# A change to a kernel

A Trainium2 kernel in Tile for eight cores. Each change is traced through the code before it is run; then its result is given, and at the end why.

## The inputs

From the reference program:

~~~python
D_MODEL = 1024
BATCH = 1
SEQ = 256
DEPTH = 2
HEAD_DIM = 64
D_MIX = D_MODEL
CONV_WIDTH = D_MIX // 2
N_CONV_GROUPS = CONV_WIDTH // HEAD_DIM
ATTN_WIDTH = D_MIX - CONV_WIDTH
N_Q_HEADS = ATTN_WIDTH // HEAD_DIM
N_KV_GROUPS = 2
Q_PER_KV = N_Q_HEADS // N_KV_GROUPS
KV_WIDTH = N_KV_GROUPS * HEAD_DIM
N_GATES = 3
CMP_LEN = 32
CMP_STRIDE = 16
CMP_HIDDEN = 256
SLC_LEN = 64
SLC_TOPK = 16
WINDOW = 512
Q_CHUNK = 32
ROPE_THETA = 500000.0
ROPE_DIM = HEAD_DIM // 4
CONV_K = 3
FFN_CONV_K = 3
D_FF = 2816
ALPHA = (2.0 * DEPTH) ** 0.25
BETA = (8.0 * DEPTH) ** -0.25
NEG = -1e30
BIG = 1e9
kernel_name = 'hymba_shortconv_nsa_convffn_deepnorm'
_drawn_inputs = setup_float32
def setup_float32(seed: int = 0) -> dict:
    key = jax.random.key(0)
    ks = jax.random.split(key, 20)
    _, in_cols = _in_split_points()
    nrm = lambda k, shape, s: jax.random.normal(k, shape, jnp.float32) * s
    L = DEPTH
    return {
        'x': nrm(ks[0], (BATCH, SEQ, D_MODEL), 1.0),
        'w_in': nrm(ks[1], (L, D_MODEL, in_cols), D_MODEL ** -0.5),
        'short_conv_w': nrm(ks[2], (L, CONV_K, CONV_WIDTH), CONV_K ** -0.5),
        'cmp_pe': nrm(ks[3], (L, 2, CMP_LEN, HEAD_DIM), 0.02),
        'cmp_w1': nrm(ks[4], (L, 2, CMP_LEN * HEAD_DIM, CMP_HIDDEN), (CMP_LEN * HEAD_DIM) ** -0.5),
        'cmp_b1': nrm(ks[5], (L, 2, CMP_HIDDEN), 0.01),
        'cmp_w2': nrm(ks[6], (L, 2, CMP_HIDDEN, HEAD_DIM), CMP_HIDDEN ** -0.5),
        'cmp_b2': nrm(ks[7], (L, 2, HEAD_DIM), 0.01),
        'head_norm_g': 1.0 + nrm(ks[8], (L, D_MIX), 0.02),
        'w_out': nrm(ks[9], (L, D_MIX, D_MODEL), BETA * D_MIX ** -0.5),
        'ln1_g': 1.0 + nrm(ks[10], (L, D_MODEL), 0.02),
        'ln1_b': nrm(ks[11], (L, D_MODEL), 0.01),
        'w_up': nrm(ks[12], (L, D_MODEL, 2 * D_FF), D_MODEL ** -0.5),
        'ffn_conv_w': nrm(ks[13], (L, FFN_CONV_K, 2 * D_FF), FFN_CONV_K ** -0.5),
        'ffn_conv_b': nrm(ks[14], (L, 2 * D_FF), 0.01),
        'w_down': nrm(ks[15], (L, D_FF, D_MODEL), BETA * D_FF ** -0.5),
        'ln2_g': 1.0 + nrm(ks[16], (L, D_MODEL), 0.02),
        'ln2_b': nrm(ks[17], (L, D_MODEL), 0.01),
    }
def setup_float32(seed=0):
    import zlib
    import numpy as np
    out = dict(_drawn_inputs(seed))
    spreads = {}
    factors = {'cmp_pe': 6.867,
     'cmp_b1': 8.0,
     'cmp_b2': 7.064,
     'head_norm_g': 5.526,
     'ln1_b': 3.385,
     'ffn_conv_b': 8.0,
     'ln2_b': 3.494}
    for name, (base, spread) in spreads.items():
        noise = np.random.default_rng([zlib.crc32(name.encode()), seed]).standard_normal(out[name].shape)
        drawn = base * np.exp(spread * noise) if base else spread * noise
        out[name] = __import__('jax').numpy.asarray(drawn.astype(out[name].dtype))
    for name, factor in factors.items():
        out[name] = (out[name] * factor).astype(out[name].dtype)
    return out
def setup_inputs():
    return {k: jnp.asarray(v).astype(jnp.bfloat16) for k, v in setup_float32(0).items()}
~~~

## The kernel

This version passes the check below. Parts that the changes do not touch are left out, as marked.

~~~python
import numpy as np
import ml_dtypes
from concourse import mybir, bass
BF = ml_dtypes.bfloat16
T, D, L, HD = 256, 1024, 2, 64
FF, FFC = 2816, 352
ALPHA = (2.0 * L) ** 0.25
NEG = -1e30
JOFF = (0, 128, 224)
def input_shard_spec():
    c8 = ("core_a", "core_b", "hbm")
    return {
# ... lines 13 to 16 left out
        "cmp_b1": (None, "core_b", "hbm"),
        "cmp_pe": (None, "core_b", None, None),
    }
def _tables():
    half = 8
    inv = 500000.0 ** (-(np.arange(half, dtype=np.float32) * 2.0 / 16))
# ... lines 23 to 25 left out
    S = np.zeros((128, T), np.float32)
    for base in (0, 64):
        for i in range(16):
            C[base + i] = cos[i % 8]
            S[base + i] = sin[i % 8]
    C1, S1 = C.copy(), S.copy()
    C1[64:], S1[64:] = 1.0, 0.0
    rope = np.stack([np.stack([C, S], 1), np.stack([C1, S1], 1)])
# ... lines 34 to 38 left out
    ident = np.eye(128, dtype=np.float32)
# ... lines 40 to 55 left out
    mats = np.concatenate(
        [inv, ident, 0.5 * ident, ALPHA * ident, 2 * ALPHA * ident, ones, rot, blk, cm, cmp.reshape(128, 128)], 1
    )
    return rope, mats
def kernel(tc, ins, outs):
    nc = tc.nc
    bf, f32 = mybir.dt.bfloat16, mybir.dt.float32
    AF, ALU, AX = mybir.ActivationFunctionType, mybir.AluOpType, mybir.AxisListType
    out = outs[0]
    rope_np, mats_np = _tables()
    rope_d = nc.inline_tensor(rope_np.astype(BF), name="rope_tab")
    mats_d = nc.inline_tensor(mats_np.astype(BF), name="mats_tab")
    rv_np = (np.arange(128)[:, None] >= 31).astype(np.float32)
    rv_d = nc.inline_tensor(rv_np, name="rowvalid_tab")
# ... lines 70 to 75 stand in the diff
        tc.sbuf_pool(name="t", bufs=1) as tp,
        tc.psum_pool(name="psb", bufs=4) as pb,
        tc.psum_pool(name="pss", bufs=4) as ps_,
    ):
        ctr = [0]
        def sb(shape, dt=bf, name=None):
            ctr[0] += 1
            return tp.tile(shape, dt, name=f"{name}_{ctr[0]}", tag=name, bufs=2)
        def big():
            return pb.tile([128, 512], f32, name="big", tag="big")
        def sml():
            return ps_.tile([128, 512], f32, name="sml", tag="sml")
        dma = nc.sync.dma_start
        mats = wp.tile([128, 10, 128], bf, name="mats")
        xt = tp.tile([128, 2, D], bf, name="xt", tag="xt", bufs=1)
        for h in range(2):
            if h == 0:
                nc.scalar.dma_start(out=mats[:, 0:2], in_=mats_d[:, 0:256].rearrange("p (a b) -> p a b", b=128))
            nc.scalar.dma_start(out=xt[:, h, :], in_=ins["x"][0, h * 128:(h + 1) * 128, :])
        invD, ident, identh, identA, ident2A, ones, rot, blk, cmask = (mats[:, i, :] for i in range(9))
        cmpm = mats[:, 9, :].rearrange("p (h c) -> p h c", h=2)
        Win = [wp.tile([128, 8, 579], bf, name=f"win{l}") for l in range(L)]
        W1 = [wp.tile([128, 16, 128], bf, name=f"w1_{l}") for l in range(L)]
        W2 = [wp.tile([128, 2, 2, 128], bf, name=f"w2_{l}") for l in range(L)]
        Wo = [wp.tile([128, 8, 128], bf, name=f"wo{l}") for l in range(L)]
        Wup = [wp.tile([128, 8, 704], bf, name=f"wup{l}") for l in range(L)]
        Wd = [wp.tile([128, 3, D], bf, name=f"wd{l}") for l in range(L)]
        def win_segs(l):
            w = ins["w_in"][l]
            segs = dict(
                q=(0, 64, 1536 + pid * 64),
# ... lines 107 to 109 left out
                vs=(448, 64, 2432 + grp * 64),
                vw=(512, 64, 2688 + grp * 64),
                g=(576, 3, 2816 + pid * 3),
                c=(320, 64, 512 + pid * 64),
                h=(384, 64, 1024 + pid * 64),
                b=(256, 64, pid * 64),
            )
            def one(n):
                d0, m, src = segs[n]
                dma(
                    out=Win[l][:, :, d0:d0 + m],
                    in_=w[:, bass.ds(src, m)].rearrange("(k p) c -> p k c", p=128),
                )
            return one
        def load_w1(l):
            dma(out=W1[l][:], in_=ins["cmp_w1"][l, 0].rearrange("(m p) h -> p m h", p=128))
        def load_w2(l):
            for a_ in range(2):
                dma(out=W2[l][:, a_, :, 0:64], in_=ins["cmp_w2"][l, a_].rearrange("(b p) d -> p b d", p=128))
        def load_wo(l):
            wo = ins["w_out"][l]
            dma(out=Wo[l][0:64], in_=wo[512:1024, :].rearrange("(r p) c -> p r c", p=64))
            dma(out=Wo[l][64:128], in_=wo[0:512, :].rearrange("(r p) c -> p r c", p=64))
        def load_wup(l, v):
            dma(
                out=Wup[l][:, :, v * FFC:(v + 1) * FFC],
                in_=ins["w_up"][l][:, bass.ds(v * FF + pid * FFC, FFC)].rearrange("(k p) c -> p k c", p=128),
            )
        def load_wd(l):
# ... lines 139 to 145 stand in the diff
        b2v = wp.tile([128, L, 64], bf, name="b2v")
        twos = wp.tile([128, 128], bf, name="twos")
        bffn = wp.tile([128, L, 2, FFC], bf, name="bffn")
        rope = wp.tile([128, 2, 2, T], bf, name="rope")
        rv = wp.tile([128, 1], f32, name="rv")
        xo = wp.tile([128, 2, 128], bf, name="xo")
        nc.gpsimd.memset(vrE[:], 0.0)
        nc.gpsimd.memset(b2v[:], 0.0)
        nc.gpsimd.memset(twos[:], 0.0)
        nc.gpsimd.memset(twos[0:1, :], 2.0)
        nc.gpsimd.memset(W2[0][:, :, :, 64:128], 0.0)
        nc.gpsimd.memset(bffn[:], 0.0)
        for l in range(L):
            nc.gpsimd.memset(Wd[l][0:32, 2, :], 0.0)
        nc.gpsimd.memset(W2[1][:, :, :, 64:128], 0.0)
        w0 = win_segs(0)
# ... lines 162 to 201 stand in the diff
            for n in ("q", "kc", "ks", "kw", "c", "h", "b", "vs", "vw", "g"):
                w1_(n)
            load_w1(1)
            load_w2(1)
        YT = {}
        for h in range(2):
            yt = sb([128, 8, 128], name="xT")
            for half in range(2):
                pt = pb.tile([128, 8, 128], bf, name="pt", tag="big")
                for k in range(4):
                    kk = half * 4 + k
                    nc.tensor.transpose(pt[:, k, :], xt[:, h, kk * 128:(kk + 1) * 128], ident)
                if half == 0:
                    nc.vector.tensor_copy(yt[:, 0:4, :], pt[:, 0:4, :])
                else:
                    nc.scalar.copy(yt[:, 4:8, :], pt[:, 0:4, :])
            YT[0, h] = yt
        gbt = tp.tile([128, 2, D], bf, name="gbt", tag="xt", bufs=1)
        def load_gbt():
            dma(out=gbt[:, 0, :], in_=ins["ln2_g"][1:2, :].broadcast_to([128, D]))
            dma(out=gbt[:, 1, :], in_=ins["ln2_b"][1:2, :].broadcast_to([128, D]))
# ... lines 223 to 229 stand in the diff
            nc.vector.tensor_copy(dst[:], pt[:, 0:n])
        def colE(i, lo=0, hi=128):
            return VCe[lo:hi, i:i + 1]
        def colL(i):
            return VCl[:, i:i + 1]
        NORMS = {(1, 0): 0, (2, 0): 1, (1, 1): 2}
        corr = wp.tile([128, 8, 128], bf, name="corr")
        nc.gpsimd.memset(corr[:], 0.0)
        def corr_cols():
            for (w, l), i in NORMS.items():
                g0 = 32 * (w - 1) + l * 8
# ... lines 241 to 265 stand in the diff
                w = min(352, n - lo)
                p = big()
                for k in range(8):
                    nc.tensor.matmul(p[:, 0:w], corr[:, k, :], W[:, k, lo:lo + w], start=k == 0, stop=k == 7)
                nc.scalar.copy(t_[:, lo:lo + w], p[:, 0:w])
            return t_, chunk
        W2T = [wp.tile([128, 2, 128], bf, name=f"w2t{l}") for l in range(L)]
        dgc3 = [wp.tile([128, 3, 128], bf, name=f"dgc3_{l}") for l in range(L)]
        def prep_w2t(l):
            pt = pb.tile([128, 1024], bf, name="ptv", tag="big")
            for hh in range(2):
                nc.tensor.transpose(pt[:, hh * 128:hh * 128 + 128], W2[l][:, 0, hh, :], ident)
            nc.scalar.mul(W2T[l][:].rearrange("p a t -> p (a t)"), pt[:, 0:256], 0.5)
        def prep_dgc(l):
            for k in range(3):
                nc.scalar.activation(dgc3[l][:, k, :], ident, AF.Copy, scale=colE(2 + l * 3 + k))
        def warm(n):
            p = big()
            for _ in range(n):
                nc.tensor.matmul(p[:], ident, mats[:, 1:5, :].rearrange("p a t -> p (a t)"), start=True, stop=True)
        mk = lambda shape, dt, name: wp.tile(shape, dt, name=name)
        rx = {}
        for l in range(L):
            for h in range(2):
                rx["hid", l, h] = mk([128, 8, 8], bf, f"rxhid{l}{h}")
                rx["mx", l, h] = mk([128, 8, 128], bf, f"rxmx{l}{h}")
                rx["y1", l, h] = mk([128, 8, 128], bf, f"rxy1{l}{h}")
                rx["s1", l, h] = mk([128, 8, 3], f32, f"rxs1{l}{h}")
                rx["d", l, h] = mk([128, 8, 128], bf, f"rxd{l}{h}")
                rx["y2", l, h] = mk([128, 8, 128], bf, f"rxy2{l}{h}")
                rx["s2", l, h] = mk([128, 8, 3 if l < L - 1 else 2], f32, f"rxs2{l}{h}")
        with tc.collective(replica_groups=GROUPS, shared_outs=[t_[:] for t_ in rx.values()], sems=len(rx)) as cc:
            semof = dict(zip(rx, cc.sems))
            def gather(key, src):
                d = rx[key]
                inc = cc.remote_dma_broadcast_einops(d[:], src, remote_sem=semof[key], repeat="R p f -> S p R f")
                cc.wait_inc(semof[key], inc, acquire=[d[:]])
                return d
            def scatter(key, src):
                d = rx[key]
                inc = cc.remote_dma_broadcast_einops(d[:], src, remote_sem=semof[key], rearrange="R P S F -> S P R F")
                cc.wait_inc(semof[key], inc, acquire=[d[:]])
            Z = {}
            for l in range(L):
                z = wp.tile([128, 2 + T], bf, name=f"zc{l}")
                nc.gpsimd.memset(z[:], 0.0)
                Z["z", l] = z
                hs = wp.tile([128, 4, 128], bf, name=f"hsall{l}")
                nc.gpsimd.memset(hs[:], 0.0)
                Z["hs", l] = hs
                Z["KC", l] = wp.tile([128, 128], bf, name=f"KC{l}")
                for h in range(2):
                    q = wp.tile([128, 2, 128], bf, name=f"qz{l}{h}")
                    nc.gpsimd.memset(q[:], 0.0)
                    Z["qz", l, h] = q
                    for nm_ in ("Pc", "o", "csq", "ms1", "ms2"):
                        t_ = wp.tile([128, 128], bf, name=f"{nm_}z{l}{h}")
                        nc.gpsimd.memset(t_[:], 0.0)
                        Z[nm_, l, h] = t_
                    hx = wp.tile([128, 8], bf, name=f"hidsrc{l}{h}")
                    nc.gpsimd.memset(hx[:], 0.0)
                    Z["hid", l, h] = hx
                    u = wp.tile([128, 2, 3, 130], bf, name=f"u{l}{h}")
# ... lines 329 to 334 left out
            corrUp = {}
            ST = {}
            XS = {}
            mhalf = wp.tile([128, 1], f32, name="mhalf")
            nc.gpsimd.memset(mhalf[:], -0.5)
            def rsq(src, eps, name):
                a = sb([128, 1], f32, name=name + "a")
                nc.vector.tensor_scalar(a[:], src, eps, None, ALU.add)
# ... lines 343 to 345 left out
            def bc(ap2, n):
                return ap2.unsqueeze(1).broadcast_to([ap2.shape[0], n, ap2.shape[1]])
            X = {}
            def p_main(l, h, kind):
                Y, W = YT[l, h], Win[l]
                p = big()
# ... lines 352 to 354 left out
                else:
                    for j, c0 in enumerate((0, 128) if kind == "A" else (256, 320)):
# ... lines 357 to 362 left out
            def p_corr(l, h, kind):
# ... lines 364 to 366 left out
                st = ST[l, h]
                if kind == "V":
                    nc.tensor.matmul(p[:, 0:131], st["row"], corrIn[l][:, 448:579], start=False, stop=True, skip_group_check=True)
                else:
                    for j, c0 in enumerate((0, 128) if kind == "A" else (256, 320)):
                        nc.tensor.matmul(p[:, j * 128:j * 128 + 128], corrIn[l][:, c0:c0 + 128], st["row"], start=False, stop=j == 1, skip_group_check=True)
            def evac(l, h, dst, src):
                if l == 0:
                    nc.scalar.copy(dst, src)
                else:
                    nc.vector.tensor_tensor(dst, src, bc(ST[l, h]["R"], 2), ALU.mult)
# ... lines 378 to 382 left out
            def a_rot(l, h):
                s1 = X["s1", l, h]
                pR = sml()
                nc.tensor.matmul(pR[:, 0:256], rot, s1[:].rearrange("p a t -> p (a t)"), start=True, stop=True)
                tS = sb([128, 2, 128], name="tS")
                tC = sb([128, 2, 128], name="tC")
                tsl = slice(h * 128, (h + 1) * 128)
                nc.vector.tensor_tensor(tC[:], s1[:], rope[:, :, 0, tsl], ALU.mult)
                nc.vector.tensor_tensor(tS[:], pR[:, 0:256].rearrange("p (a t) -> p a t", a=2), rope[:, :, 1, tsl], ALU.mult)
                qk = sb([128, 2, 128], name="qk")
                nc.vector.tensor_tensor(qk[:], tC[:], tS[:], ALU.add)
                QK[l, h] = qk
                KC = Z["KC", l]
                nc.vector.tensor_copy(KC[0:64, h * 64:h * 64 + 64], qk[64:128, 0, 0::2])
                nc.vector.tensor_copy(KC[64:128, h * 64:h * 64 + 64], qk[64:128, 0, 1::2])
                q = Z["qz", l, h]
                nc.scalar.mul(q[0:64, 0, :], qk[0:64, 0, :], 0.125)
                nc.scalar.mul(q[64:128, 1, :], qk[0:64, 0, :], 0.125)
            def a_hid(l, h):
                KC = Z["KC", l]
                n, c0 = (7, 0) if h == 0 else (8, 56)
                pH = sml()
# ... lines 405 to 410 left out
                nc.vector.tensor_scalar(hx[:, 0:n], pH[:, 0:n], hb[l][:], None, ALU.add)
                nc.vector.tensor_tensor(ha[:, 0:n], hx[:, 0:n], hx[:, 0:n], ALU.mult)
                nc.vector.tensor_scalar(ha[:, 0:n], ha[:, 0:n], 0.044715, 1.0, ALU.mult, ALU.add)
                nc.vector.tensor_tensor(hz[:, 0:n], ha[:, 0:n], hx[:, 0:n], ALU.mult)
                nc.scalar.activation(ht[:, 0:n], hz[:, 0:n], AF.Tanh, scale=0.7978845608028654)
                hsrc = Z["hid", l, h]
                nc.vector.scalar_tensor_tensor(hsrc[:, 0:n], ht[:, 0:n], 1.0, hx[:, 0:n], ALU.add, ALU.mult)
                gather(("hid", l, h), hsrc[:])
            def v_fin(l, h):
# ... lines 420 to 423 left out
                if l == 0:
                    nc.scalar.copy(vb[:], pV[:, 0:128])
# ... lines 426 to 463 left out
            def scores(l, h):
# ... lines 465 to 468 left out
                for br in range(2):
                    for kb in range(h + 1):
                        d_ = pS3[:, br, kb * 128:(kb + 1) * 128]
# ... lines 472 to 516 left out
            def cmp1(l, h):
                P, q2, nm, sm, rs, gs = X["at", l, h]
                nn = 8 if h == 0 else 40
                hs = Z["hs", l]
                c0 = 0 if h == 0 else 32
                nc.vector.tensor_copy(hs[:, :, c0:c0 + 8], rx["hid", l, h][:, bass.ds(g4, 4), :])
                pC = sml()
                for hh in range(2):
                    nc.tensor.matmul(pC[:, 0:nn], q2[:, hh * 128:hh * 128 + 128], hs[:, hh, 0:nn], start=hh == 0, stop=False)
                nc.tensor.matmul(pC[:, 0:nn], ident, cmpm[:, h, 0:nn], start=False, stop=True)
                nc.vector.tensor_reduce(nm[:, 0:1], pC[:, 0:nn], AX.X, ALU.max, negate=True)
                Pc = Z["Pc", l, h]
                nc.scalar.activation(Pc[:, 0:nn], pC[:, 0:nn], AF.Exp, bias=nm[:, 0:1], accum_out=sm[:, 0:1])
                pVc = sml()
                for hh in range(2):
                    nc.tensor.matmul(pVc[:, 0:64], hs[:, 2 + hh, :], W2[l][:, 1, hh, 0:64], start=hh == 0, stop=False)
                nc.tensor.matmul(pVc[:, 0:64], twos[:], b2v[:, l, :], start=False, stop=True)
                vc = sb([128, 64], name="vc")
                nc.scalar.mul(vc[:], pVc[:, 0:64], 0.5)
                X["vc", l, h] = vc
            def cmp2(l, h):
                P, q2, nm, sm, rs, gs = X["at", l, h]
                pCT = sml()
                nc.tensor.matmul(pCT[:, 0:128], Z["Pc", l, h][:], ident, start=True, stop=True)
                PcT = sb([128, 128], name="PcT")
                nc.scalar.copy(PcT[:], pCT[:, 0:128])
                nc.vector.reciprocal(rs[:, 0:1], sm[:, 0:1])
                nc.vector.scalar_tensor_tensor(gs[:, 0:1], GT[l, h][:, 0:1], 1.0, rs[:, 0:1], ALU.add, ALU.mult)
                if h == 0:
                    nc.vector.tensor_tensor(gs[:, 0:1], gs[:, 0:1], rv[:], ALU.mult)
                X["PcT", l, h] = PcT
            def cmp3(l, h):
                gs = X["at", l, h][5]
                pO = sml()
                nc.tensor.matmul(pO[:, 0:64], X["PcT", l, h][:], X["vc", l, h][:], start=True, stop=True)
                o3 = sb([128, 64], f32, name="o3")
                nc.vector.scalar_tensor_tensor(o3[:], pO[:, 0:64], gs[:, 0:1], X["o2", l, h][:], ALU.mult, ALU.add)
                osq = sb([128, 64], name="osq")
                oss = sb([128, 1], f32, name="oss")
                nc.scalar.activation(osq[:], o3[:], AF.Square, scale=0.0625, accum_out=oss[:])
                ro = rsq(oss[:], 1e-6, "ro")
                o = Z["o", l, h]
                nc.vector.tensor_scalar(o[:, 0:64], o3[:], ro[:], 0.5, ALU.mult, ALU.mult)
            def cmp4(l, h):
                mx = X["mx", l, h]
                pX = sml()
                nc.tensor.matmul(pX[:, 0:128], Z["o", l, h][:], ident, start=True, stop=True)
                nc.vector.tensor_scalar(mx[0:64], pX[0:64, 0:128], colE(8 + l, 0, 64), None, ALU.mult)
                gather(("mx", l, h), mx[:])
            def finish_slice(which, l, h, y, yg):
                gather((f"y{which}", l, h), yg[:])
                sq = sb([128, 128], name="ysq")
                nc.vector.tensor_tensor(sq[:], y[:], y[:], ALU.mult)
                p = sml()
# ... lines 571 to 575 left out
            def stat_cols(which, l, h):
                a = rx[f"s{which}", l, h]
                ss = sb([128, 3], f32, name="ssum")
                nc.vector.tensor_reduce(ss[:], a[:].rearrange("p r s -> p s r"), AX.X, ALU.add)
                var = sb([128, 1], f32, name="var")
                nc.vector.scalar_tensor_tensor(var[:], ss[:, 0:1], ss[:, 1:2], ss[:, 2:3], ALU.mult, ALU.add)
                ve = sb([128, 1], f32, name="ve")
                nc.vector.tensor_scalar(ve[:], var[:], 0.0, 1e-5, ALU.max, ALU.add)
# ... lines 584 to 586 left out
            def lnstat(which, l, h):
                ss, ve, r = stat_cols(which, l, h)
                ms = Z[f"ms{which}", l, h]
                i2 = 2 * NORMS[which, l]
                nc.scalar.copy(ms[:, i2:i2 + 1], ss[:, 0:1])
                dr = sb([128, 2, 128], name="dr")
                nc.scalar.activation(dr[:, 1, :], ident, AF.Copy, scale=ss[:, 0:1])
                nc.vector.tensor_scalar(dr[:, 0, :], ident, r[:], None, ALU.mult)
                nc.vector.tensor_scalar(ms[:, i2 + 1:i2 + 2], ve[:], r[:], None, ALU.mult)
                rh = sb([128, 1], f32, name="rh")
                nc.vector.tensor_scalar(rh[:], r[:], 0.5, None, ALU.mult)
                return dict(ms=ms, dr=dr, r=r, rh=rh)
            def lnrows(st):
                ms, dr = st["ms"], st["dr"]
                pw = sml()
                nc.tensor.matmul(pw[:, 0:128], ms[:], ident, start=True, stop=True)
                nc.tensor.matmul(pw[:, 128:256], ones, dr[:, 0, :], start=True, stop=True)
                rr = sb([128, 256], name="rr")
                nc.scalar.copy(rr[:], pw[:, 0:256])
                st.update(row=rr[:, 0:128], R=rr[:, 128:256])
            def lnmean(st):
                pM = sml()
                nc.tensor.matmul(pM[:, 0:128], ones, st["dr"][:, 1, :], start=True, stop=True)
                Mm = sb([128, 128], name="Mm")
                nc.scalar.copy(Mm[:], pM[:, 0:128])
                st.update(M=Mm[:])
            def own_norm(which, l, st, y, scale):
# ... lines 614 to 616 left out
                nc.vector.tensor_tensor(t2[:], t1[:], st["R"], ALU.mult)
                t3 = sb([128, 128], name=f"on3{which}")
                nc.vector.tensor_scalar(t3[:], t2[:], colL(4 * (which - 1) + l), colL(4 * (which - 1) + 2 + l), ALU.mult, ALU.add)
                if scale == 1.0:
                    return t3
                t4 = sb([128, 128], name=f"on4{which}")
                nc.vector.tensor_scalar(t4[:], t3[:], scale, None, ALU.mult)
                return t4
            def outp(l, h):
                A = rx["mx", l, h]
                p = sml()
# ... lines 628 to 635 left out
                nc.scalar.copy(y[:], p[:, 0:128])
                nc.vector.tensor_scalar(yg[:], y[:], colL(0 + l), None, ALU.mult)
                finish_slice(1, l, h, y, yg)
                return y
            def up_main(l, h, v):
                Y = rx["y1", l, h]
                p = big()
                for j in range(3):
                    c0 = v * FFC + JOFF[j]
                    for k in range(8):
                        nc.tensor.matmul(p[:, j * 128:j * 128 + 128], Wup[l][:, k, c0:c0 + 128], Y[:, k, :], start=(j == 0 and k == 0), stop=False, skip_group_check=True)
                X["up", l, h, v] = p
            def up_corr(l, h, v, st):
                p = X["up", l, h, v]
                for j in range(3):
                    c0 = v * FFC + JOFF[j]
                    nc.tensor.matmul(p[:, j * 128:j * 128 + 128], corrUp[l][:, c0:c0 + 128], st["row"], start=False, stop=j == 2, skip_group_check=True)
                u = Z["u", l, h]
                nc.vector.tensor_tensor(u[:, v, :, 2:130], p[:, 0:384].rearrange("p (a t) -> p a t", a=3), bc(st["R"], 3), ALU.mult)
                if h == 0:
                    nc.scalar.copy(Z["u", l, 1][:, v, :, 0:2], u[:, v, :, 128:130])
            def up_conv(l, h, v):
                u = Z["u", l, h]
                pc = big()
                pc3 = pc[:, 0:384].rearrange("p (a t) -> p a t", a=3)
                for j in range(3):
                    for k in range(3):
                        nc.tensor.matmul(pc3[:, j, :], dgw[l][:, v, j, k, :], u[:, v, j, k:k + 128], start=k == 0, stop=False)
                    nc.tensor.matmul(pc3[:, j, :], bffn[:, l, v, JOFF[j]:JOFF[j] + 128], ones, start=False, stop=True)
                if v == 1:
                    tg = sb([128, 384], name="tg")
                    nc.scalar.activation(tg[:], pc[:, 0:384], AF.Tanh, scale=0.5)
                    ta = sb([128, 384], name="ta")
                    nc.vector.scalar_tensor_tensor(ta[:], tg[:], 1.0, pc[:, 0:384], ALU.add, ALU.mult)
                    X["ta", l, h] = ta
                else:
                    hh = sb([128, 384], name="hh")
                    nc.vector.tensor_tensor(hh[:], X["ta", l, h][:], pc[:, 0:384], ALU.mult)
                    X["hh", l, h] = hh
# ... lines 675 to 691 stand in the diff
                p = sml()
                for R in range(8):
                    nc.tensor.matmul(p[:, 0:128], ident, A[:, R, :], start=R == 0, stop=False)
                nc.tensor.matmul(p[:, 0:128], ident, XS["x1", l, h][:], start=False, stop=True)
                y = sb([128, 128], name="y2")
                yg = sb([128, 128], name="yg2")
                nc.scalar.mul(y[:], p[:, 0:128], 0.5)
                nc.vector.tensor_scalar(yg[:], y[:], colL(4 + l), None, ALU.mult)
                finish_slice(2, l, h, y, yg)
                YT[l + 1, h] = rx["y2", l, h]
                return y
            def last_down(l, h):
                A = rx["d", l, h]
                p = sml()
                for R in range(8):
                    nc.tensor.matmul(p[:, 0:128], A[:, R, :], ident, start=R == 0, stop=False)
# ... lines 708 to 712 left out
                gather(("y2", l, h), y[:])
                nc.scalar.activation(jk[:], p[:, 0:128], AF.Square, scale=0.5, accum_out=st[:, 1:2])
                gather(("s2", l, h), st[:])
            def fin_stat(l, h):
                a = rx["s2", l, h]
                ss = sb([128, 2], f32, name="ssF")
                nc.vector.tensor_reduce(ss[:], a[:].rearrange("p r s -> p s r"), AX.X, ALU.add)
                mu = sb([128, 1], f32, name="muF")
                nc.vector.tensor_scalar(mu[:], ss[:, 0:1], 1.0 / D, None, ALU.mult)
                nv = sb([128, 1], f32, name="nvF")
                nc.vector.scalar_tensor_tensor(nv[:], ss[:, 0:1], mu[:], ss[:, 1:2], ALU.mult, ALU.subtract)
                var = sb([128, 1], f32, name="varF")
                nc.vector.tensor_scalar(var[:], nv[:], -1.0 / D, 0.0, ALU.mult, ALU.max)
                r = rsq(var[:], 1e-5, "rF")
                nmr = sb([128, 1], f32, name="nmr")
                nc.vector.tensor_scalar(nmr[:], mu[:], r[:], -1.0, ALU.mult, ALU.mult)
                return mu, r, nmr
            def fin_cols(l, h, c, mu, r, nmr):
                cs = slice(c * 512, (c + 1) * 512)
                Yf = rx["y2", l, h][:].rearrange("p r c -> p (r c)")
                t1 = sb([128, 512], name="f1")
                if c == 0:
                    nc.vector.tensor_scalar(t1[:], Yf[:, cs], mu[:], r[:], ALU.subtract, ALU.mult)
                else:
# ... lines 737 to 749 stand in the diff
                        p_main(l, 0, "A")
# ... lines 751 to 780 stand in the diff
                        b_fin(l, 0)
                        v_fin(l, 0)
                        a_rot(l, 0)
                        p_main(l, 1, "B")
                        lnrows(sb_)
                        a_fin(l, 1)
                        a_hid(l, 0)
                        p_main(l, 1, "V")
                        b_fin(l, 1)
# ... lines 790 to 850 stand in the diff
                    up_corr(l, 0, 1, sa)
                    up_corr(l, 0, 0, sa)
                    up_main(l, 1, 1)
                    lnrows(sb_)
                    up_conv(l, 0, 1)
                    up_main(l, 1, 0)
                    up_corr(l, 1, 1, sb_)
# ... lines 858 to 887 stand in the diff
~~~

## The check

Each version is built for the chip and then run in the instruction-level simulator with its race detector on. The run must end, and the outputs must be finite and agree with the reference within bounds. A version can fail by a data race, a semaphore race, a deadlock, NaN or inf, wrong values, a read of memory that it has not written, or a refusal by the build. The simulator fills memory that was never written with NaN and refuses most reads of bytes that still belong to an earlier tile. Tile gives a tile its slot at its first write; tiles of one tag take their slots in the order in which the code first writes them, while other ready work may be reordered; a deadlock over slots is found when the kernel is built. The race detector takes semaphore waits and drains, with what follows from them, as order. Queue order serves between TensorE's matmuls and transposes, except in the row-tile case below; on another engine it does not order a compute instruction's write after an earlier compute instruction's read, whatever the distance. It also counts as data races, when nothing orders them, two engines on one PSUM bank and 32-partition quadrant, reads included; two matmuls from different row tiles of one tiling mode into one bank and quadrant; and two Pool instructions in which different Q7 cores both read or both write the same 16 partitions, the cores being counted from each operand's start partition. A wait on an engine's compute instruction covers its earlier compute instructions. Most reads of SBUF or PSUM bytes last written under another tensor's name are refused, padding included.

## Change 1, to the kernel above

~~~diff
--- before.py
+++ after.py
@@ -70,6 +70,7 @@
     pid = nc.sync.partition_id()
     grp = (pid >> 2) & 1
     kvi = (pid >> 1) & 1
+    g4 = ((nc.vector.partition_id() >> 2) & 1) * 4
     GROUPS = [list(range(8))]
     with (
         tc.sbuf_pool(name="w", bufs=1) as wp,
@@ -139,7 +140,7 @@
             wd = ins["w_down"][l]
             dma(out=Wd[l][:, 0:2, :], in_=wd[0:256].rearrange("(j p) c -> p j c", p=128))
             dma(out=Wd[l][32:128, 2, :], in_=wd[256:352])
-        vrC = wp.tile([32, 128], bf, name="vrC")
+        vrC = wp.tile([34, 128], bf, name="vrC")
         vrE = wp.tile([12, 128], bf, name="vrE")
         vrL = wp.tile([44, 128], bf, name="vrL")
         vrA = wp.tile([64, 128], bf, name="vrA")
@@ -162,40 +163,43 @@
         for n in ("q", "kc", "ks", "kw"):
             w0(n)
         dma(out=mats[:, 2:], in_=mats_d[:, 256:].rearrange("p (a b) -> p a b", b=128))
-        dma(out=vrC[:], in_=ins["cmp_pe"].rearrange("l o (m a) d -> (l o m) (a d)", a=2))
-        dma(out=vrE[0:2, :], in_=ins["cmp_b1"].rearrange("l o h -> (l o) h"))
+        dma(out=vrC[0:32, :], in_=ins["cmp_pe"].rearrange("l o (m a) d -> (l o m) (a d)", a=2))
+        dma(out=vrC[32:34, :], in_=ins["cmp_b1"].rearrange("l o h -> (l o) h"))
         dma(out=rope[:, 0], in_=rope_d[bass.ds(kvi, 1)].rearrange("o p a t -> p (o a) t"))
         dma(out=rope[:, 1], in_=rope_d[0])
+        load_w1(0)
         dma(out=vrE[2:8, 64:128], in_=ins["short_conv_w"].rearrange("l k c -> (l k) c"))
         dma(out=vrE[8:10, 0:64], in_=ins["head_norm_g"][:, bass.ds(512 + pid * 64, 64)])
         dma(out=vrE[8:10, 64:128], in_=ins["head_norm_g"][:, bass.ds(pid * 64, 64)])
-        load_w1(0)
         dma(out=vrE[10:12, 0:64], in_=ins["cmp_b2"][:, 0, :])
+        cw = ins["ffn_conv_w"].rearrange("l k (v f) -> (l k) v f", v=2)
+        for j in range(3):
+            dma(out=vrL[8 + 12 * j:20 + 12 * j, :], in_=cw[:, :, bass.ds(pid * FFC + JOFF[j], 128)])
+        w0("c")
+        w0("h")
+        w0("b")
+        for i, n in enumerate(("ln1_g", "ln1_b", "ln2_g", "ln2_b")):
+            dma(out=vrL[2 * i:2 * i + 2, :], in_=ins[n][:, bass.ds(pid * 128, 128)])
         load_w2(0)
-        for n in ("c", "h", "b", "vs", "vw", "g"):
-            w0(n)
+        w0("vs")
+        w0("vw")
+        w0("g")
         dma(out=b2v[0:1], in_=ins["cmp_b2"][:, 1, :].rearrange("(o l) d -> o l d", o=1))
         dma(out=rv[:], in_=rv_d[:, :])
         load_wo(0)
         dma(out=xo[:], in_=ins["x"][0, :, bass.ds(pid * 128, 128)].rearrange("(h p) c -> p h c", p=128))
-        for i, n in enumerate(("ln1_g", "ln1_b", "ln2_g", "ln2_b")):
-            dma(out=vrL[2 * i:2 * i + 2, :], in_=ins[n][:, bass.ds(pid * 128, 128)])
-        cw = ins["ffn_conv_w"].rearrange("l k (v f) -> (l k) v f", v=2)
-        for j in range(3):
-            dma(out=vrL[8 + 12 * j:20 + 12 * j, :], in_=cw[:, :, bass.ds(pid * FFC + JOFF[j], 128)])
+        load_wup(0, 0)
         for i, n in enumerate(("ln1_g", "ln1_b", "ln2_g", "ln2_b")):
             dma(out=vrA[16 * i:16 * i + 16, :], in_=ins[n].rearrange("l (k p) -> (l k) p", p=128))
+        load_wup(0, 1)
         for l in range(L):
             dma(
                 out=bffn[0:1, l],
                 in_=ins["ffn_conv_b"][l:l + 1].rearrange("o (v f) -> o v f", v=2)[:, :, bass.ds(pid * FFC, FFC)],
             )
+        load_wd(0)
         def hold(elem, dep):
             nc.gpsimd.tensor_copy(elem, dep)
-        def loads_ffn(l, dep):
-            hold(Wup[l][0:1, 0, FFC:FFC + 1], dep)
-            load_wup(l, 1)
-            load_wup(l, 0)
         def loads_next(dep):
             hold(Win[1][0:1, 0, 0:1], dep)
             w1_ = win_segs(1)
@@ -223,7 +227,7 @@
         VCe = wp.tile([128, 12], f32, name="VCe")
         VCl = wp.tile([128, 44], f32, name="VCl")
         VCa = wp.tile([128, 64], bf, name="VCa")
-        VCc = wp.tile([128, 32], bf, name="VCc")
+        VCc = wp.tile([128, 34], bf, name="VCc")
         def vec_cols(src, n, dst):
             pt = pb.tile([128, 1024], bf, name="ptv", tag="big")
             nc.tensor.transpose(pt[:, 0:n], src[0:n, :], ident[0:n, 0:n])
@@ -241,25 +245,22 @@
                 nc.vector.tensor_scalar(corr[:, :, 2 * i], VCa[:, g0:g0 + 8], -1.0, None, ALU.mult)
                 nc.vector.tensor_copy(corr[:, :, 2 * i + 1], VCa[:, g0 + 16:g0 + 24])
         hb = []
-        dgw = []
         def prep_bias(l):
             p = sml()
             for m in range(16):
                 nc.tensor.matmul(p[:, 0:1], W1[l][:, m, :], VCc[:, l * 16 + m:l * 16 + m + 1], start=m == 0, stop=m == 15)
             t_ = wp.tile([128, 1], f32, name=f"hb{l}")
-            nc.vector.tensor_tensor(t_[:], p[:, 0:1], colE(l), ALU.add)
+            nc.vector.tensor_tensor(t_[:], p[:, 0:1], VCc[:, 32 + l:33 + l], ALU.add)
             hb.append(t_)
         VCw = wp.tile([128, 3, L, 3, 2], bf, name="VCw")
-        def prep_dg(l):
-            t_ = wp.tile([128, 2, 3, 3, 128], bf, name=f"dgw{l}")
-            for v in (1, 0):
-                nc.vector.tensor_tensor(
-                    t_[:, v],
-                    ident.unsqueeze(1).unsqueeze(1).broadcast_to([128, 3, 3, 128]),
-                    VCw[:, :, l, :, v].unsqueeze(3).broadcast_to([128, 3, 3, 128]),
-                    ALU.mult,
-                )
-            dgw.append(t_)
+        dgw = [wp.tile([128, 2, 3, 3, 128], bf, name=f"dgw{l}") for l in range(L)]
+        def prep_dg(l, v, j):
+            nc.gpsimd.tensor_tensor(
+                dgw[l][:, v, j],
+                ident.unsqueeze(1).broadcast_to([128, 3, 128]),
+                VCw[:, j, l, :, v].unsqueeze(2).broadcast_to([128, 3, 128]),
+                ALU.mult,
+            )
         def prep_corr(W, n, name):
             t_ = wp.tile([128, n], bf, name=name)
             def chunk(lo):
@@ -675,17 +676,17 @@
             def dn_part(l, h):
                 hh = X["hh", l, h]
                 ys = sb([128, 8, 128], name="ys")
-                for half in range(2):
-                    p = big()
-                    for s_ in range(4):
-                        S = half * 4 + s_
+                for qd in range(4):
+                    p = sml()
+                    for s_ in range(2):
+                        S = qd * 2 + s_
                         for j in range(3):
                             nc.tensor.matmul(p[:, s_ * 128:s_ * 128 + 128], Wd[l][:, j, S * 128:S * 128 + 128], hh[:, j * 128:j * 128 + 128], start=j == 0, stop=j == 2)
-                    d_ = ys[:, half * 4:half * 4 + 4, :].rearrange("p s t -> p (s t)")
-                    if half == 0:
-                        nc.vector.tensor_copy(d_, p[:])
+                    d_ = ys[:, qd * 2:qd * 2 + 2, :].rearrange("p s t -> p (s t)")
+                    if qd % 2 == 0:
+                        nc.vector.tensor_copy(d_, p[:, 0:256])
                     else:
-                        nc.scalar.copy(d_, p[:])
+                        nc.scalar.copy(d_, p[:, 0:256])
                 scatter(("d", l, h), ys[:])
             def down(l, h):
                 A = rx["d", l, h]
@@ -737,13 +738,11 @@
                     nc.scalar.activation(t1[:], Yf[:, cs], AF.Identity, bias=nmr[:], scale=r[:])
                 t2 = sb([128, 512], name="f2")
                 nc.vector.tensor_tensor(t2[:], t1[:], gbt[:, 0, cs], ALU.mult)
-                t3 = sb([128, 512], name="f3")
+                t3 = sb([128, 512], name=f"f3{h}{c}")
                 nc.vector.tensor_tensor(t3[:], t2[:], gbt[:, 1, cs], ALU.add)
                 dma(out=out[0, h * 128:(h + 1) * 128, cs], in_=t3[:])
             y1, y2 = {}, {}
-            g4 = ((nc.vector.partition_id() >> 2) & 1) * 4
             EN = mybir.EngineType
-            cups = []
             with tc.manual_schedule(engines={EN.Pool, EN.PE, EN.SP}):
                 for l in range(L):
                     if l == 0:
@@ -751,30 +750,33 @@
                         a_fin(l, 0)
                         p_main(l, 1, "A")
                         a_fin(l, 1)
-                        vec_cols(vrC, 32, VCc)
+                        vec_cols(vrC, 34, VCc)
                         a_rot(l, 0)
-                        vec_cols(vrE, 12, VCe)
+                        a_rot(l, 1)
                         prep_bias(0)
                         a_hid(l, 0)
-                        a_rot(l, 1)
+                        vec_cols(vrE, 12, VCe)
                         a_hid(l, 1)
                         prep_dgc(0)
-                        prep_w2t(0)
                         for h in range(2):
                             p_main(l, h, "B")
                             b_fin(l, h)
+                        vec_cols(vrL, 44, VCl)
+                        nc.vector.tensor_copy(VCw[:].rearrange("p a b c d -> p (a b c d)"), VCl[:, 8:44])
+                        for j in range(3):
+                            prep_dg(0, 1, j)
+                        prep_w2t(0)
                         for h in range(2):
                             p_main(l, h, "V")
                             v_fin(l, h)
                     else:
-                        sa = ST[l, 0] = lnstat(2, l - 1, 0)
-                        sb_ = ST[l, 1] = lnstat(2, l - 1, 1)
                         hold(Wo[1][0:1, 0, 0:1], sb_["r"][0:1, 0:1])
                         load_wo(1)
+                        load_wup(1, 0)
                         load_wup(1, 1)
-                        load_wup(1, 0)
                         for kind in "ABV":
                             p_main(l, 0, kind)
+                        cin(352)
                         lnrows(sa)
                         a_fin(l, 0)
                         p_main(l, 1, "A")
@@ -790,61 +792,57 @@
                         a_rot(l, 1)
                         v_fin(l, 1)
                         a_hid(l, 1)
+                    scores(l, 0)
                     conv(l, 0)
-                    scores(l, 0)
+                    scores(l, 1)
                     conv(l, 1)
-                    scores(l, 1)
                     convn(l, 0)
                     pt(l, 0)
                     convn(l, 1)
+                    if l == 0:
+                        for j in range(3):
+                            prep_dg(0, 0, j)
+                    else:
+                        hold(Wd[1][0:1, 0, 0:1], rx["hid", 1, 1][0:1, 0, 0:1])
+                        load_wd(1)
+                    cmp1(l, 0)
                     pv(l, 0)
-                    cmp1(l, 0)
                     convm(l, 0)
                     pt(l, 1)
                     cmp2(l, 0)
+                    warm(1)
+                    cmp1(l, 1)
+                    cmp3(l, 0)
                     convm(l, 1)
                     pv(l, 1)
-                    cmp3(l, 0)
+                    cmp2(l, 1)
                     if l == 0:
-                        loads_ffn(0, rx["hid", 0, 1][0:1, 0, 0:1])
-                        load_wd(0)
-                    else:
-                        hold(Wd[1][0:1, 0, 0:1], rx["hid", 1, 1][0:1, 0, 0:1])
-                        load_wd(1)
-                        load_gbt()
-                    cmp1(l, 1)
+                        vec_cols(vrA, 64, VCa)
+                        corr_cols()
+                    corrUp[l], cup = prep_corr(Wup[l], 704, f"cup{l}")
                     warm(1)
                     cmp4(l, 0)
-                    cmp2(l, 1)
+                    cmp3(l, 1)
+                    warm(2)
+                    cup(0)
+                    cmp4(l, 1)
                     if l > 0:
                         for h in range(2):
                             lnmean(ST[l, h])
                             XS[l, h] = own_norm(2, l - 1, ST[l, h], y2[h], 1.0)
-                    else:
-                        vec_cols(vrL, 44, VCl)
-                        nc.vector.tensor_copy(VCw[:].rearrange("p a b c d -> p (a b c d)"), VCl[:, 8:44])
-                        vec_cols(vrA, 64, VCa)
-                        corr_cols()
-                    cmp3(l, 1)
-                    corrUp[l], cup = prep_corr(Wup[l], 704, f"cup{l}")
-                    if l == 0:
-                        warm(2)
-                    else:
-                        cup(0)
-                    cmp4(l, 1)
-                    if l == 0:
-                        cup(0)
-                        prep_dg(0)
-                        prep_dg(1)
-                    else:
-                        warm(4)
                     y1[0] = outp(l, 0)
+                    cup(352)
                     y1[1] = outp(l, 1)
-                    cup(352)
                     sa = lnstat(1, l, 0)
                     sb_ = lnstat(1, l, 1)
                     if l == 0:
                         loads_next(sb_["r"][0:1, 0:1])
+                        for v in (1, 0):
+                            for j in range(3):
+                                prep_dg(1, v, j)
+                    else:
+                        hold(gbt[0:1, 0, 0:1], sb_["r"][0:1, 0:1])
+                        load_gbt()
                     up_main(l, 0, 1)
                     up_main(l, 0, 0)
                     lnrows(sa)
@@ -858,30 +856,31 @@
                     up_corr(l, 1, 0, sb_)
                     up_conv(l, 0, 0)
                     up_conv(l, 1, 1)
-                    up_conv(l, 1, 0)
-                    dn_part(l, 0)
                     for h, st in enumerate((sa, sb_)):
                         lnmean(st)
                         XS["x1", l, h] = own_norm(1, l, st, y1[h], 2 * ALPHA if l == 0 else 1.0)
+                    up_conv(l, 1, 0)
+                    dn_part(l, 0)
                     dn_part(l, 1)
                     if l == 0:
                         corrIn[1], cin = prep_corr(Win[1], 579, "cin1")
                         y2[0] = down(l, 0)
+                        sa = ST[1, 0] = lnstat(2, 0, 0)
                         prep_dgc(1)
-                        cin(0)
-                        y2[1] = down(l, 1)
-                        cin(352)
                         prep_bias(1)
                         prep_w2t(1)
+                        y2[1] = down(l, 1)
+                        sb_ = ST[1, 1] = lnstat(2, 0, 1)
+                        cin(0)
                     else:
                         warm(2)
                         last_down(l, 0)
-                        warm(4)
+                        warm(2)
                         last_down(l, 1)
             with tc.manual_schedule(engines={EN.Pool, EN.DVE, EN.Activation, EN.SP}):
                 f0 = fin_stat(L - 1, 0)
                 fin_cols(L - 1, 0, 0, *f0)
+                fin_cols(L - 1, 0, 1, *f0)
                 f1 = fin_stat(L - 1, 1)
-                fin_cols(L - 1, 0, 1, *f0)
                 fin_cols(L - 1, 1, 0, *f1)
                 fin_cols(L - 1, 1, 1, *f1)
~~~

### Trace

1. The diff, in order.
- `g4` moves to the top of the kernel.
- `vrC` and `VCc` grow to 34 rows/columns and take `cmp_b1`.
- SP loads are reordered: `vrL` rows come earlier, `load_wup(0,*)` and `load_wd(0)` lose their hold, and `loads_ffn` is removed.
- `prep_bias` reads `VCc[:, 32 + l:33 + l]`.
- `dgw` becomes two tiles made up front, written by Pool in [128,3,128] pieces.
- `dn_part` uses four `sml` tiles instead of two `big`.
- `f3` becomes four tags.
- Calls in both layers are reordered: scores/conv, cmp1 to cmp4, `cup`, `cin`, `lnstat`, own norms and `load_gbt`.

2. Bias rows. `dma(out=vrC[0:32, :]...)` covers 2·2·... = L·1·16 = 32 rows under the per-core shard (`cmp_pe` splits its second axis), and `vrC[32:34]` takes the two `cmp_b1` rows. Are all 34 rows written before `vec_cols(vrC, 34, VCc)`? Yes, 32 + 2 = 34. The transpose reads `ident[0:34, 0:34]`, and `VCc` has 34 columns. Column 32+l is `cmp_b1[l]`. In `prep_bias`, one input is PSUM f32 and the other SBUF bf16: only one PSUM operand, legal on VectorE. The `cmp_pe` columns l·16+m reach at most 31, so nothing collides.

3. `vrE` rows 0:2 lose their DMA. Are they NaN at the transpose of 12 rows? `nc.gpsimd.memset(vrE[:], 0.0)` writes them, so zeros go to `VCe` columns 0 and 1. The only printed reader of `colE(l)` was `prep_bias`, now changed.

4. `vec_cols(vrE...)` now follows `a_hid(0, 0)`. The printed body of `a_hid` reads `hb[l]`, which comes from `VCc`. Its lines 405 to 410 are left out, so nothing is claimed of them beyond that. `prep_dgc(0)`, which reads `colE(2..4)`, still follows. `cmp4`'s `colE(8 + l)` is far later.

5. `prep_dg` on Pool. Operands are `ident` and `VCw`, both SBUF bf16, with output `dgw`, SBUF bf16. No PSUM operand, as the Trainium skill requires of GPSIMD. Index check: `vrL` row 8+12j+(l·3+k)·2+v becomes `VCl` column the same; `VCw` flat index j·12+l·6+k·2+v is its [j, l, k, v]. The slice `VCw[:, j, l, :, v]` is [128,3] over k, and `dgw[l][:, v, j]` is [k,128]. For j=0, l=0, v=1: columns 9, 11, 13, the three taps. For j=2, l=1, v=0: 8+24+6 = 38, 40, 42. These agree with `dgw[l][:, v, j, k, :]` in `up_conv`.

6. Who orders `dgw`? For l=0, v=1 is written after the `VCw` copy; v=0 is written before `cmp1(0, 0)`; all six l=1 pieces follow `loads_next`. Every `up_conv` comes later in the code, and Tile's tracked dependencies give PE its wait on Pool. Could Pool neighbours race? All these start at partition 0 and cover 128 partitions, so each Q7 core stays on its own 16. The one-element holds use partition 0 on both sides, core 0. Closed.

7. Weight loads without holds. `Wup[0]` has no earlier writer. `Wd[0][0:32, 2, :]` is memset by Pool and the DMAs take `[:, 0:2]` and `[32:128, 2]`, disjoint bytes. `W2[0]` columns 64:128 are memset, 0:64 loaded.

8. `gbt` shares the one `xt` slot. Its first write is now the Pool `hold(gbt[0:1, 0, 0:1], ...)`. Can it wait for ever? The `xt` readers are the opening transposes, long finished and not dependent on this point. The first DMA follows the hold as a tracked overwrite of the same bytes, and the second stands behind the first in SP's order, which `manual_schedule` fixes; both halves are fully loaded before `fin_cols`.

9. Layer hand-over. `sa = ST[1, 0] = lnstat(2, 0, 0)` follows `down(0, 0)`, whose `finish_slice` is what feeds `s2`; `sb_` follows `down(0, 1)`. Does this overwrite a live `dr` or `r` in the two-slot tags? The order is (1,0,0), (1,0,1), (2,0,0), (2,0,1). The first pair's `dr` is last read by `lnrows` and by `lnmean`, which stand before `dn_part`. The new pair's `dr` is read by `lnmean(ST[l, h])` in layer 1 before `lnstat(1, 1, *)` first writes. Both lifetimes fit, and `rr` follows the same pattern.

10. `cin(352)` now runs after three layer-1 `p_main`. `big` has 4 slots: A, B and V hold three, `cin(352)` the fourth, freed by its scalar copy, which waits for nothing held. `p_main(1, 1, "A")` then finds a slot. Coverage: 0:352 then w = min(352, 227) = 227, to 579. The first reader is `p_corr`, called after it; `p_main`'s printed lines do not read `corrIn`. Closed.

11. Attention order. `cmp1(l, 0)` before `pv(l, 0)` needs q2 and sm from `scores`. `cmp3(l, 0)` reads `o2` of `pv(l, 0)`, earlier; `cmp3(l, 1)` follows `pv(l, 1)` and `cmp2(l, 1)`; `cmp4` follows both `convm`. `cmp1(l, 1)` writes `hs` columns 32:40 while `pVc` of h=0 may read them: Tile tracks that WAR, and `vc` has two slots for two live tiles. Whichever values h=0 sees there, `Pc` columns from 8 up are zero. Bodies of `conv`, `convn`, `convm`, `pt` and `pv` are left out, so their PSUM lifetimes are not counted.

12. `cup(0)` follows `corr_cols` for l=0; `cup(352)` precedes `up_corr`. 352+352 = 704 columns are all written.

13. `dn_part`: qd=0 gives S=0,1; qd=3 gives S=6,7. Two groups per bank run one after the other, each closed at j=2 before the next start, so the bits the second start clears are no longer needed. Only columns 0:256 are read, all written. Four allocations against four `sml` slots, each freed by one copy.

14. Space: four `f3` tags, two slots of 1024 bytes each, are 8192 against 2048, so 6144 more. The visible weights, receive buffers and state come to roughly 147 KB, and the visible temporaries leave several KiB under about 208 KiB; the complete total cannot be formed.

15. Cross-core order: the gathers keep hid 0, hid 1, mx 0, mx 1 on every core. The early `hold` on `rx["hid", 1, 1]` follows both sends, so no core waits on a send queued behind it.

16. Weighing: no fault follows from the printed lines. The riskiest new access is the `corrIn[1]` read with `cin(352)` delayed; its place before the first `a_fin(l, 0)` closes it. What remains is the unseen PSUM lifetimes and the space total. The forecast is a pass.

Verdict before the run: it passes the check (chance of passing: 82 in 100).

### Result

The version passed the check.

## Why change 1 passed

A near version read memory that it had not written, or went out of bounds:

~~~text
concourse.bass_interp.WorkerFailure: Worker process crashed during simulation: 1 (exit code 1), 2 (exit code 1), 3 (exit code 1), 4 (exit code 1), 5 (exit code 1), 6 (exit code 1), 7 (exit code 1), 8 (exit code 1)
Worker 1 raised RuntimeError: Attempt to read data for sbuf tensor VCe_217 (id: 33) accessed memory that's uninitialized
(The other workers' errors are in this exception's `raised`, and on stderr.)
~~~

From that version to this one:

~~~diff
--- before.py
+++ after.py
@@ -141,5 +141,5 @@
             dma(out=Wd[l][:, 0:2, :], in_=wd[0:256].rearrange("(j p) c -> p j c", p=128))
             dma(out=Wd[l][32:128, 2, :], in_=wd[256:352])
-        vrC = wp.tile([32, 128], bf, name="vrC")
+        vrC = wp.tile([34, 128], bf, name="vrC")
         vrE = wp.tile([12, 128], bf, name="vrE")
         vrL = wp.tile([44, 128], bf, name="vrL")
@@ -164,6 +164,6 @@
             w0(n)
         dma(out=mats[:, 2:], in_=mats_d[:, 256:].rearrange("p (a b) -> p a b", b=128))
-        dma(out=vrC[:], in_=ins["cmp_pe"].rearrange("l o (m a) d -> (l o m) (a d)", a=2))
-        dma(out=vrE[0:2, :], in_=ins["cmp_b1"].rearrange("l o h -> (l o) h"))
+        dma(out=vrC[0:32, :], in_=ins["cmp_pe"].rearrange("l o (m a) d -> (l o m) (a d)", a=2))
+        dma(out=vrC[32:34, :], in_=ins["cmp_b1"].rearrange("l o h -> (l o) h"))
         dma(out=rope[:, 0], in_=rope_d[bass.ds(kvi, 1)].rearrange("o p a t -> p (o a) t"))
         dma(out=rope[:, 1], in_=rope_d[0])
@@ -228,5 +228,5 @@
         VCl = wp.tile([128, 44], f32, name="VCl")
         VCa = wp.tile([128, 64], bf, name="VCa")
-        VCc = wp.tile([128, 32], bf, name="VCc")
+        VCc = wp.tile([128, 34], bf, name="VCc")
         def vec_cols(src, n, dst):
             pt = pb.tile([128, 1024], bf, name="ptv", tag="big")
@@ -251,5 +251,5 @@
                 nc.tensor.matmul(p[:, 0:1], W1[l][:, m, :], VCc[:, l * 16 + m:l * 16 + m + 1], start=m == 0, stop=m == 15)
             t_ = wp.tile([128, 1], f32, name=f"hb{l}")
-            nc.vector.tensor_tensor(t_[:], p[:, 0:1], colE(l), ALU.add)
+            nc.vector.tensor_tensor(t_[:], p[:, 0:1], VCc[:, 32 + l:33 + l], ALU.add)
             hb.append(t_)
         VCw = wp.tile([128, 3, L, 3, 2], bf, name="VCw")
@@ -751,5 +751,5 @@
                         p_main(l, 1, "A")
                         a_fin(l, 1)
-                        vec_cols(vrC, 32, VCc)
+                        vec_cols(vrC, 34, VCc)
                         a_rot(l, 0)
                         a_rot(l, 1)
~~~

The place most easily broken is the compression bias. In layer 0 `prep_bias(0)` now runs before `vec_cols(vrE, 12, VCe)`, the only printed call that writes `VCe`. A bias add that still read `colE(l)` would therefore read `VCe` bytes that nothing has written.

The version reads `VCc[:, 32 + l:33 + l]` instead. `dma(out=vrC[0:32, :]...)` and `dma(out=vrC[32:34, :]...)` fill all 34 rows, and `vec_cols(vrC, 34, VCc)` writes all 34 columns before `prep_bias(0)`. Columns 32 and 33 are `cmp_b1` for the two layers, and the matmul columns stop at 31.

The near version differs only in these lines: it keeps 32 rows, sends `cmp_b1` to `vrE[0:2, :]` and adds `colE(l)`. Its message names `VCe_217` as uninitialized, which is that read. The deciding rule has its first half from the check and the message: for most reads a tile's bytes must be written before the read; and Tile does not move the later write ahead of a read that the code places first. In the passing kernel before the change, `vec_cols(vrE, 12, VCe)` stood ahead of `prep_bias(0)`.

On a chip. No chip run of this version is shown, and a pass in the simulator leaves that open.

The trace in hindsight. The forecast was right. Step 2 decided it: 32 + 2 rows, 34 columns, bias at 32 + l. Steps 3 and 4 saw the moved `vrE` transpose without saying outright that `prep_bias(0)` now precedes it.

Step 15 holds: the printed calls give hid 0, hid 1, mx 0, mx 1 in both layers. `cc.wait_inc` as used here only announces a count and holds no engine. What waits is a later read of the acquired buffer, such as the `hold` on `rx["hid", 1, 1]`, and both hid sends of layer 1 stand before it on every core.

Step 1 says that `load_wd(0)` lost its hold: the removed `hold` wrote only an element of `Wup[0]`, and `load_wd(0)` was held back through it by SP's fixed order, behind `load_wup(0, 1)`.

Step 14's "roughly 147 KB" counts only the visible tiles, as the step says; the complete total, which it leaves open, is settled by the build. The pass also settles step 11's unseen PSUM lifetimes for the simulator.

To carry over. When a column-building transpose is moved later in a reordered schedule, list every reader of its destination that now precedes it, and check that each reads only bytes that are already written.
